# A change to a kernel

A Trainium2 kernel in Tile. Each change is traced through the code before it is run; then its result is given, and at the end why.

## The inputs

From the reference program:

~~~python
D_MODEL = 1024
BATCH = 1
SEQ = 1024
DEPTH = 1
DEC_BATCH = 1
DEC_SEQ = 32
PAST_LEN = 256
CHUNK = 64
N_HEADS_A = 8
HEAD_DIM = 64
WIDTH_A = N_HEADS_A * HEAD_DIM
IDX_HEADS = 4
IDX_DIM = 64
TOPK_MAX = 256
N_GROUPS_B = 4
GROUP_DIM_B = 128
WIDTH_B = N_GROUPS_B * GROUP_DIM_B
GMLP_CHUNK = 128
MIX_WIDTH = WIDTH_A + WIDTH_B
D_FF = 4 * D_MODEL
ROPE_THETA = 10000.0
EPS = 1e-6
Q_BLOCK = 128
SPLIT_SIZES = (WIDTH_A, WIDTH_A, WIDTH_A, IDX_HEADS * IDX_DIM, IDX_DIM, IDX_HEADS, WIDTH_B, WIDTH_B)
IN_WIDTH = 3 * WIDTH_A + IDX_HEADS * IDX_DIM + IDX_DIM + IDX_HEADS + 2 * WIDTH_B
SPLIT_POINTS = (WIDTH_A, 2 * WIDTH_A, 3 * WIDTH_A, 3 * WIDTH_A + IDX_HEADS * IDX_DIM, 3 * WIDTH_A + IDX_HEADS * IDX_DIM + IDX_DIM, 3 * WIDTH_A + IDX_HEADS * IDX_DIM + IDX_DIM + IDX_HEADS, 3 * WIDTH_A + IDX_HEADS * IDX_DIM + IDX_DIM + IDX_HEADS + WIDTH_B)
kernel_name = "hybrid_dsa_gmlp_streaming_step"
_drawn_inputs = setup_inputs
def setup_inputs(seed: int = 0) -> dict:
    key = jax.random.key(seed)
    ks = jax.random.split(key, 24)
    n = jax.random.normal
    f = jnp.float32
    return {
        "x_prompt": n(ks[0], (BATCH, SEQ, D_MODEL), f),
        "x_sample": n(ks[1], (DEC_BATCH, DEC_SEQ, D_MODEL), f),
        "c_prompt": n(ks[2], (BATCH, D_MODEL), f),
        "c_sample": n(ks[3], (DEC_BATCH, D_MODEL), f),
        "cache_k": n(ks[4], (DEPTH, DEC_BATCH, PAST_LEN, N_HEADS_A, HEAD_DIM), f),
        "cache_v": n(ks[5], (DEPTH, DEC_BATCH, PAST_LEN, N_HEADS_A, HEAD_DIM), f),
        "cache_kidx": n(ks[6], (DEPTH, DEC_BATCH, PAST_LEN, IDX_DIM), f),
        "w_ada": n(ks[7], (DEPTH, D_MODEL, 6 * D_MODEL), f) * (0.5 * D_MODEL ** -0.5),
        "b_ada": n(ks[8], (DEPTH, 6 * D_MODEL), f) * 0.01,
        "norm1_g": 1.0 + 0.05 * n(ks[9], (DEPTH, D_MODEL), f),
        "norm2_g": 1.0 + 0.05 * n(ks[10], (DEPTH, D_MODEL), f),
        "w_in": n(ks[11], (DEPTH, D_MODEL, IN_WIDTH), f) * (D_MODEL ** -0.5),
        "q_norm_g": 1.0 + 0.05 * n(ks[12], (DEPTH, HEAD_DIM), f),
        "k_norm_g": 1.0 + 0.05 * n(ks[13], (DEPTH, HEAD_DIM), f),
        "gmlp_ln_g": 1.0 + 0.05 * n(ks[14], (DEPTH, WIDTH_B), f),
        "gmlp_ln_b": 0.01 * n(ks[15], (DEPTH, WIDTH_B), f),
        "gmlp_ws": n(ks[16], (DEPTH, N_GROUPS_B, GMLP_CHUNK, GMLP_CHUNK), f) * (GMLP_CHUNK ** -0.5),
        "gmlp_bs": 1.0 + 0.1 * n(ks[17], (DEPTH, N_GROUPS_B, GMLP_CHUNK), f),
        "w_out": n(ks[18], (DEPTH, MIX_WIDTH, D_MODEL), f) * (MIX_WIDTH ** -0.5),
        "w_ff1": n(ks[19], (DEPTH, D_MODEL, D_FF), f) * (D_MODEL ** -0.5),
        "w_ff2": n(ks[20], (DEPTH, D_FF, D_MODEL), f) * (D_FF ** -0.5),
    }
def setup_inputs(seed=0):
    import zlib
    import numpy as np
    out = dict(_drawn_inputs(seed))
    spreads = {}
    factors = {'b_ada': 3.345, 'q_norm_g': 23.655, 'gmlp_ln_b': 5.706, 'gmlp_bs': 3.674, 'norm2_g': 2.75}
    for name, (base, spread) in spreads.items():
        noise = np.random.default_rng([zlib.crc32(name.encode()), seed]).standard_normal(out[name].shape)
        drawn = base * np.exp(spread * noise) if base else spread * noise
        out[name] = __import__('jax').numpy.asarray(drawn.astype(out[name].dtype))
    for name, factor in factors.items():
        out[name] = (out[name] * factor).astype(out[name].dtype)
    return out
~~~

## The kernel

This version passes the check below.

~~~python
from contextlib import ExitStack
import numpy as np
import concourse.bass as bass
import concourse.tile as tile
from concourse import mybir
from concourse.masks import make_identity
from concourse._compat import with_exitstack
F32 = mybir.dt.float32
F32R = mybir.dt.float32r
BF16 = mybir.dt.bfloat16
F16 = mybir.dt.float16
I32 = mybir.dt.int32
I16 = mybir.dt.int16
U16 = mybir.dt.uint16
AF = mybir.ActivationFunctionType
OP = mybir.AluOpType
AX = mybir.AxisListType
P = 128
D = 1024
KT = D // P
T = 1024
TS = 32
NT = T + TS
PAST = 256
SD = PAST + TS
NH = 8
HD = 64
NB = T // P
FF = 4096
EPS = 1e-6
TOPK = 256
TOPK_S = 72
MASKED = -3.0e38
NEG = -float(2 ** 100)
CW = 352
NCK = 3
CQ, CK, CV, CI, CU, CG = 0, 512, 1024, 1536, 1860, 2372
def blocks():
    return [(b, b * P, P) for b in range(NB)] + [(NB, T, TS)]
def pieces(t0, n):
    out, t = [], t0
    while t < t0 + n:
        c = t // CW
        m = min(t0 + n, (c + 1) * CW) - t
        out.append((c, t - c * CW, t - t0, m))
        t += m
    return out
@with_exitstack
def hybrid_step(ctx: ExitStack, tc: tile.TileContext, i, o):
    nc = tc.nc
    PS = bass.MemoryType.PSUM
    cst = ctx.enter_context(tc.tile_pool(name="cst", bufs=1))
    drm = ctx.enter_context(tc.tile_pool(name="drm", bufs=1, space=bass.MemoryType.DRAM))
    phz = ExitStack()
    psz = phz.enter_context(tc.tile_pool(name="psz", bufs=1, space=PS, reuse_waits="tile"))
    sp = ctx.enter_context(tc.tile_pool(name="sp", bufs=1, reuse_waits="tile"))
    phk = ExitStack()
    wz = phk.enter_context(tc.tile_pool(name="wz", bufs=1, reuse_waits="tile"))
    wk = phk.enter_context(tc.tile_pool(name="wk", bufs=1, reuse_waits="tile"))
    def slot(shape, dt, name):
        return sp.tile(shape, dt, name=name, tag="S", bufs=15)
    def pa(name):
        return psz.tile([P, 512], F32, name=name, tag="A", bufs=4)
    def pb(name):
        return psz.tile([P, 512], F32, name=name, tag="B", bufs=2)
    def tp(name="tp"):
        return psz.tile([P, 512], F32, name=name, tag="C", bufs=2)
    def small(n, name, bufs=4, dt=F32):
        return cst.tile([P, n], dt, name=name, tag=f"sm_{name}", bufs=bufs)
    def p4(name):
        t = wk.tile([P, 2, 512], F32, name=name, tag="P4", bufs=4)
        return t[:, 0, :], t[:, 1, :]
    def k4(shape, dt, name):
        return wk.tile(shape, dt, name=name, tag="K4", bufs=2)
    def r2k(name, n=512, dt=F32):
        return wz.tile([P, n], dt, name=name, tag="RL", bufs=2)
    def rsqrt(x, m, n, name, eng):
        y = small(n, name + "y")
        a = small(n, name + "a")
        eng.tensor_scalar(y.bitcast(I32)[:m], x.bitcast(I32), -0.5, float(0x5F3759DF), op0=OP.mult, op1=OP.add)
        for _ in range(3):
            eng.tensor_tensor(a[:m], y[:m], y[:m], op=OP.mult)
            if eng is nc.vector:
                eng.scalar_tensor_tensor(a[:m], a[:m], -0.5, x, op0=OP.mult, op1=OP.mult)
                eng.scalar_tensor_tensor(y[:m], a[:m], 1.5, y[:m], op0=OP.add, op1=OP.mult)
            else:
                eng.tensor_tensor(a[:m], a[:m], x, op=OP.mult)
                eng.tensor_scalar(a[:m], a[:m], -0.5, 1.5, op0=OP.mult, op1=OP.add)
                eng.tensor_tensor(y[:m], y[:m], a[:m], op=OP.mult)
        return y
    rows = p4("rows")[0][:, :P]
    nc.gpsimd.memset(rows, 0.0)
    for r0, src in ((64, i["c_prompt"]), (72, i["c_sample"]), (0, i["norm1_g"]), (8, i["norm2_g"]), (16, i["b_ada"])):
        nc.sync.dma_start(rows[r0:r0 + src.shape[1] // P], src.rearrange("a (r c) -> (a r) c", c=P))
    nc.sync.dma_start(rows[80:84], i["gmlp_bs"][0])
    ident = cst.tile([P, P], F32, name="ident")
    make_identity(nc, ident)
    identr = cst.tile([P, P], F32R, name="identr")
    nc.vector.tensor_copy(identr, ident)
    pr = tp()
    nc.tensor.transpose(pr[:, :P], rows, ident)
    col = cst.tile([P, 84], F32, name="col")
    nc.vector.tensor_copy(col, pr[:, :84])
    n1c, n2c, bac, bsc = col[:, 0:8], col[:, 8:16], col[:, 16:64], col[:, 80:84]
    silu = cst.tile([P, KT, 32], F32, name="silu")
    nc.gpsimd.memset(silu, 0.0)
    for s in range(2):
        nc.scalar.activation(silu[:, :, s], col[:, 64 + 8 * s:72 + 8 * s], AF.Silu)
    mod = cst.tile([P, 48, 2], F32, name="mod")
    def ada(cc, bank):
        ps = bank("ada")
        for hf in range(2):
            w = slot([P, 4, 512], F32, f"wada{cc}_{hf}")
            nc.sync.dma_start(w, i["w_ada"][0, hf * 512:(hf + 1) * 512, cc * 512:(cc + 1) * 512].rearrange("(k p) c -> p k c", p=P))
            for j in range(4):
                nc.tensor.matmul(ps[32 * j:32 * j + 32, :], silu[:, 4 * hf + j, :], w[:, j, :], start=hf == 0, stop=hf == 1)
        mr = w[:, 0, :]
        nc.scalar.copy(mr, ps)
        pt = pb("adat")
        for c in range(4):
            nc.tensor.transpose(pt[:, c * P:(c + 1) * P], mr[:, c * P:(c + 1) * P], ident)
        m = mod[:, 4 * cc:4 * cc + 4, :]
        nc.vector.tensor_reduce(m, pt.rearrange("p (c j s) -> p c s j", c=4, j=4)[:, :, 0:2, :], AX.X, OP.add)
        nc.vector.tensor_tensor(m, m, bac[:, 4 * cc:4 * cc + 4, None].to_broadcast([P, 4, 2]), op=OP.add)
    def scale_of(sc, g, name):
        a = cst.tile([P, KT, 2], F32, name=name)
        nc.vector.tensor_scalar(a, mod[:, 8 * sc:8 * sc + 8, :], 1.0, None, op0=OP.add)
        nc.vector.tensor_tensor(a, a, g[:, :, None].to_broadcast([P, KT, 2]), op=OP.mult)
        return a
    xin = []
    def load_x(b):
        xs = slot([P, 2, D], F32, f"x{b}")
        if b < NB:
            nc.sync.dma_start(xs, i["x_prompt"][0, b * P:(b + 2) * P, :].rearrange("(a p) d -> p a d", p=P))
        else:
            nc.sync.dma_start(xs[:TS, 0, :], i["x_sample"][0])
        xin.extend([xs[:, 0, :], xs[:, 1, :]])
    def zweights(c0, n):
        w = []
        for k in range(KT):
            raw = wz.tile([P, 512], F32, name="wraw", tag="R2", bufs=3)[:, :n]
            nc.sync.dma_start(raw, i["w_in"][0, k * P:(k + 1) * P, c0:c0 + n])
            ws = wz.tile([P, 2, 512], F32R, name="wsp", tag="W", bufs=8)[:, :, :n]
            nc.scalar.copy(ws[:, 0], raw)
            nc.gpsimd.tensor_tensor(ws[:, 1], raw, ws[:, 0].bitcast(F32), op=OP.subtract)
            w.append(ws)
        return w
    load_x(0)
    wi = zweights(CI, 324)
    for cc in range(4):
        ada(cc, pa)
    a1 = scale_of(1, n1c, "a1")
    for b in range(2, NB + 1, 2):
        load_x(b)
    h = []
    for b, t0, m in blocks():
        s = b // NB
        x = xin[b]
        hb = slot([P, KT, 2, P], F32R, f"h{b}") if b < NB else wk.tile([P, KT, 2, TS], F32R, name="h8")
        h.append(hb)
        jk = r2k("jk", D, BF16)
        ss = small(1, "ss")
        nc.scalar.activation(jk[:m], x[:m], AF.Square, accum_out=ss[:m])
        nc.vector.tensor_scalar(ss[:m], ss[:m], 1.0 / D, EPS, op0=OP.mult, op1=OP.add)
        r = rsqrt(ss[:m], m, 1, "rx", nc.gpsimd)
        nc.vector.tensor_scalar(x[:m], x[:m], r[:m], None, op0=OP.mult)
        hf = k4([P, KT, P], F32, "hf")
        for q in range(2):
            pt = tp("xt")
            for c in range(4):
                nc.tensor.transpose(pt[:, c * P:c * P + m], x[:m, (4 * q + c) * P:(4 * q + c + 1) * P], ident[:m, :m])
            for c in range(4):
                k = 4 * q + c
                nc.vector.tensor_scalar(hf[:, k, :m], pt[:, c * P:c * P + m], a1[:, k, s:s + 1], mod[:, k, s:s + 1], op0=OP.mult, op1=OP.add)
        nc.scalar.copy(hb[:, :, 0, :], hf[:, :, :m])
        nc.gpsimd.tensor_tensor(hb[:, :, 1, :], hf[:, :, :m], hb[:, :, 0, :].bitcast(F32), op=OP.subtract)
    gq = cst.tile([P, 2, HD], F32, name="gq")
    for j, g in enumerate((i["q_norm_g"], i["k_norm_g"])):
        nc.sync.dma_start(gq[:, j, :], g.to_broadcast([P, HD]))
    def table(b, j, name):
        t = wk.tile([P, 2, HD], F32, name=name, tag="TB", bufs=2)
        nc.sync.dma_start(t, i["trig"][:, b])
        if j is not None:
            g = gq[:, j, :]
            nc.gpsimd.tensor_tensor(t[:, 0, :], t[:, 0, :], g, op=OP.mult)
            for d, e in ((0, 32), (32, 0)):
                nc.gpsimd.tensor_tensor(t[:, 1, d:d + 32], t[:, 1, d:d + 32], g[:, e:e + 32], op=OP.mult)
        return t
    def rope(x, t2, tb, m, nh, e2):
        for d, e in ((0, 32), (32, 0)):
            e2.tensor_tensor(t2[:, :, d:d + 32], x[:, :, e:e + 32], tb[:m, 1, None, d:d + 32].to_broadcast([m, nh, 32]), op=OP.mult)
        e2.tensor_tensor(x, x, tb[:m, 0, None, :].to_broadcast([m, nh, HD]), op=OP.mult)
    def twice(x, m, n):
        return x[:, :, None, :].to_broadcast([m, n, 2, HD])
    def heads(x, n=NH):
        return x.rearrange("p (a c) -> p a c", a=n)
    PASSES = ((0, 0), (0, 1), (1, 0))
    def zgroup(w, n, post):
        bl = blocks()
        for g in (bl[0:2], bl[2:4], bl[4:6], bl[6:7], bl[7:9]):
            ps = [pa("z") for _ in g]
            for k in range(KT):
                for p, (b, t0, m) in zip(ps, g):
                    for q, (x, y) in enumerate(PASSES):
                        nc.tensor.matmul(p[:m, :n], h[b][:, k, x, :], w[k][:, y, :], start=k == 0 and q == 0, stop=k == KT - 1 and q == 2)
            for p, (b, t0, m) in zip(ps, g):
                post(b, t0, m, p)
    kist = slot([P, NT + PAST], F32R, "kist")
    wcol = cst.tile([P, NB + 1, 4], F32, name="wcol")
    sc_a = slot([P, 1920], F32, "sc_a")
    sc_b = slot([P, 1920], F32, "sc_b")
    sc_c = slot([P, 384 + SD + 1024 + 256], F32, "sc_c")
    nc.gpsimd.memset(sc_c[:, 384:384 + SD], 0.0)
    lnr = sc_c[:, 384 + SD:384 + SD + 1024].rearrange("p (j c) -> p j c", j=2)
    band = sc_c[:, 384 + SD + 1024:]
    nc.gpsimd.memset(band, 0.0)
    nc.gpsimd.memset(band[0:64, 192:256], NEG)
    score = {7: sc_a[:, 0:1024], 6: sc_a[:, 1024:1920], 5: sc_b[:, 0:768], 4: sc_b[:, 768:1408], 3: sc_b[:, 1408:1920], 2: sc_c[:, 0:384], NB: sc_c[:, 384:384 + SD]}
    def stack_k(dst, src, m, n, name):
        k2 = (wk.tile([P, 1, 2, HD], F32R, name=name, tag="KI", bufs=2) if n == 1 else k4([P, NH, 2, HD], F32R, name))
        nc.scalar.copy(k2[:m, :, 0, :], src)
        nc.gpsimd.tensor_tensor(k2[:m, :, 1, :], src, k2[:m, :, 0, :].bitcast(F32), op=OP.subtract)
        for c in range(0, n, 4):
            pt = tp("kst").bitcast(F32R)
            nn = min(4, n - c)
            for a in range(nn):
                nc.tensor.transpose(pt[:, a * P:a * P + m], k2[:m, c + a].rearrange("p a c -> p (a c)"), identr[:m, :m])
            pt = pt.rearrange("p (a c) -> p a c", c=P)[:, :, :m]
            for a in range(0, nn, 2):
                e = min(2, nn - a)
                nc.scalar.copy(dst(c + a, e), pt[:, a:a + e].bitcast(F32))
    def stack_q(src, m, n, dst):
        for c in range(0, n, 4):
            pt = tp("qst")
            for a in range(4):
                nc.tensor.transpose(pt[:, a * P:a * P + m], src[:, (c + a) * P:(c + a + 1) * P], ident[:m, :m])
            pt = pt.rearrange("p (a c) -> p a c", c=P)[:, :, :m]
            nc.scalar.copy(dst[:, c:c + 4, 0, :m], pt)
            nc.vector.tensor_tensor(dst[:, c:c + 4, 1, :m], pt, dst[:, c:c + 4, 0, :m].bitcast(F32), op=OP.subtract)
    def score_block(b, qs):
        m, k0, n = (P, 0, (b + 1) * P) if b < NB else (TS, T, SD)
        for c0 in range(0, n, 512):
            w = min(512, n - c0)
            acc = score[b][:m, c0:c0 + w]
            for hh in range(4):
                ps = pb("isc")
                for q in range(2):
                    nc.tensor.matmul(ps[:m, :w], qs[:, hh, q, :m], kist[:, k0 + c0:k0 + c0 + w], start=q == 0, stop=q == 1)
                rl = r2k("rl")
                nc.scalar.activation(rl[:m, :w], ps[:m, :w], AF.Relu)
                if hh == 0:
                    nc.vector.tensor_scalar(acc, rl[:m, :w], wcol[:m, b, 0:1], None, op0=OP.mult)
                else:
                    nc.vector.scalar_tensor_tensor(acc, rl[:m, :w], wcol[:m, b, hh:hh + 1], acc, op0=OP.mult, op1=OP.add)
        if b < NB:
            nc.vector.memset(score[b][0:64, n - 64:n], MASKED)
    def post_idx(b, t0, m, ps):
        z, t2 = p4("zi")
        nc.scalar.copy(z[:m, :324], ps[:m, :324])
        nc.vector.tensor_scalar(wcol[:m, b, :], z[:m, 320:324], 1.0 / 16.0, None, op0=OP.mult)
        rope(heads(z[:m, :320], 5), heads(t2[:m, :320], 5), table(b, None, "tbi"), m, 5, nc.vector)
        nc.vector.tensor_tensor(z[:m, 256:320], z[:m, 256:320], t2[:m, 256:320], op=OP.add)
        nc.sync.dma_start(o[4][0, 0, t0:t0 + m, :] if b < NB else o[7][0, 0], z[:m, 256:320])
        k0 = t0 if b < NB else T + PAST
        stack_k(lambda a, e: kist[:, None, k0:k0 + m], z[:m, None, 256:320], m, 1, "ki2")
        if b >= 2:
            qs = k4([P, 4, 2, P], F32R, "qis")
            q2 = p4("qi2")[0]
            nc.vector.tensor_tensor(q2[:m].rearrange("p (a s c) -> p a s c", a=4, s=2), twice(heads(z[:m, :256], 4), m, 4), twice(heads(t2[:m, :256], 4), m, 4), op=OP.add)
            stack_q(q2[:m], m, 4, qs)
            score_block(b, qs)
    for c in range(2):
        ck = p4("cki")[0][:, :HD]
        nc.sync.dma_start(ck, i["cache_kidx"][0, 0, c * P:(c + 1) * P, :])
        stack_k(lambda a, e: kist[:, None, T + c * P:T + (c + 1) * P], ck[:, None, :], P, 1, "cki2")
    zgroup(wi, 324, post_idx)
    kstn = cst.tile([P, NH, TS], F32R, name="kstn")
    qd = drm.tile([T + P, D], F32, name="qd")
    gmd = drm.tile([P, 4, 2, NT], F32, name="gmd")
    def norm_rope(m, ps, tb, name):
        z, t2 = p4(name + "z")
        nc.scalar.copy(z[:m], ps[:m])
        ss = small(NH, "ssh")
        nc.scalar.activation(ps[:m], ps[:m], AF.Square)
        nc.vector.tensor_reduce(ss[:m], heads(ps[:m]), AX.X, OP.add)
        nc.vector.tensor_scalar(ss[:m], ss[:m], 1.0 / HD, EPS, op0=OP.mult, op1=OP.add)
        r = rsqrt(ss[:m], m, NH, "rh", nc.vector)
        rope(heads(z[:m]), heads(t2[:m]), tb, m, NH, nc.gpsimd)
        nc.vector.tensor_tensor(z[:m], z[:m], t2[:m], op=OP.add)
        return z, r[:m, :, None].to_broadcast([m, NH, HD])
    def post_k(b, t0, m, ps):
        x, r = norm_rope(m, ps, table(b, 1, "tbk"), "k")
        nc.vector.tensor_tensor(heads(x[:m]), heads(x[:m]), r, op=OP.mult)
        nc.sync.dma_start((o[2][0, 0, t0:t0 + m] if b < NB else o[5][0, 0]).rearrange("t h d -> t (h d)"), x[:m])
        if b < NB:
            stack_k(lambda a, e: kst[a // 2][:, :, t0:t0 + m], heads(x[:m]), m, NH, "k2")
        else:
            stack_k(lambda a, e: kstn[:, a:a + e, :], heads(x[:m]), m, NH, "k2")
    def post_q(b, t0, m, ps):
        x, r = norm_rope(m, ps, table(b, 0, "tbq"), "q")
        q2 = wk.tile([P, NH, 2, HD], F32, name="q2", tag="P4", bufs=4)
        nc.vector.tensor_tensor(q2[:m], twice(heads(x[:m]), m, NH), twice(r, m, NH), op=OP.mult)
        nc.sync.dma_start(qd[t0:t0 + m], q2[:m].rearrange("p a s c -> p (a s c)"))
    def post_v(b, t0, m, ps):
        v = p4("v")[b % 2]
        nc.scalar.copy(v[:m], ps[:m])
        nc.sync.dma_start((o[3][0, 0, t0:t0 + m] if b < NB else o[6][0, 0]).rearrange("t h d -> t (h d)"), v[:m])
    for j, g in enumerate((i["gmlp_ln_g"], i["gmlp_ln_b"])):
        nc.sync.dma_start(lnr[:, j, :], g.to_broadcast([P, 512]))
    wsT = wk.tile([P, 4, P], F32, name="wsT")
    pt = tp("wst")
    for g in range(4):
        wn = p4("wsn")[0][:, :P]
        nc.sync.dma_start(wn, i["gmlp_ws"][0, g])
        nc.gpsimd.affine_select(wn, wn, pattern=[[-1, P]], compare_op=OP.is_ge, fill=0.0, base=0, channel_multiplier=1)
        nc.tensor.transpose(pt[:, g * P:(g + 1) * P], wn, ident)
    nc.scalar.copy(wsT, pt.rearrange("p (g c) -> p g c", g=4))
    us = []
    def post_u(b, t0, m, ps):
        if b == NB:
            us.append(wk.tile([P, 512], F32, name="u8"))
        else:
            if b % 4 == 0:
                u4 = slot([P, 4, 512], F32, f"u{b}")
                us.extend([u4[:, j] for j in range(4)])
        nc.scalar.activation(us[b][:m], ps[:m], AF.Gelu_apprx_tanh)
    def post_vg(b, t0, m, ps):
        g, x = p4("vg")
        st = small(4, "lst")
        nc.scalar.activation(g[:m], ps[:m], AF.Gelu_apprx_tanh, accum_out=st[:m, 0:1])
        nc.gpsimd.tensor_scalar(st[:m, 1:2], st[:m, 0:1], -1.0 / 512, 0.0, op0=OP.mult, op1=OP.add)
        nc.scalar.activation(x[:m], g[:m], AF.Square, bias=st[:m, 1:2], accum_out=st[:m, 2:3])
        nc.vector.scalar_tensor_tensor(g[:m], g[:m], st[:m, 1:2], lnr[:m, 0, :], op0=OP.add, op1=OP.mult)
        nc.gpsimd.tensor_scalar(st[:m, 2:3], st[:m, 2:3], 1.0 / 512, EPS, op0=OP.mult, op1=OP.add)
        r = rsqrt(st[:m, 2:3], m, 1, "rl", nc.gpsimd)
        nc.gpsimd.tensor_scalar(g[:m], g[:m], r[:m], 0.0, op0=OP.mult, op1=OP.add)
        nc.gpsimd.tensor_tensor(g[:m], g[:m], lnr[:m, 1, :], op=OP.add)
        if b == NB:
            nc.sync.dma_start(o[8][0, 0], g[:m])
        pm = tp("mixp")
        for q in range(4):
            nc.tensor.matmul(pm[:m, q * P:(q + 1) * P], wsT[:m, q, :m], g[:m, q * P:(q + 1) * P], start=True, stop=True)
        for q in range(4):
            nc.scalar.activation(x[:m, q * P:(q + 1) * P], pm[:m, q * P:(q + 1) * P], AF.Identity, bias=bsc[:m, q:q + 1])
        nc.gpsimd.tensor_tensor(x[:m], x[:m], us[b][:m], op=OP.mult)
        pt = tp("gmt")
        for q in range(4):
            nc.tensor.transpose(pt[:, q * P:q * P + m], x[:m, q * P:(q + 1) * P], ident[:m, :m])
        pt = pt.rearrange("p (k c) -> p k c", c=P)[:, :, :m]
        gt = k4([P, 4, 2, P], F32R, "gmt")
        nc.scalar.copy(gt[:, :, 0, :m], pt)
        nc.vector.tensor_tensor(gt[:, :, 1, :m], pt, gt[:, :, 0, :m].bitcast(F32), op=OP.subtract)
        nc.sync.dma_start(gmd[:, :, :, t0:t0 + m], gt[:, :, :, :m].bitcast(F32))
    def find_top(bs, name, act):
        G = len(bs)
        ncol = [score[b].shape[1] for b in bs]
        ks = [TOPK if b < NB else TOPK_S for b in bs]
        cnt, cna, kap, sgn, tr, acc, hi, lo, th = [cst.tile([P, G], F32, name=name + x) for x in ("cnt", "cna", "kap", "sgn", "tr", "acc", "hi", "lo", "th")]
        kc = cst.tile([P, 2, G], F32, name=name + "kc")
        for j in range(G):
            nc.gpsimd.memset(kc[:, 0, j:j + 1], float(ks[j]))
            nc.gpsimd.memset(kc[:, 1, j:j + 1], float(ncol[j] + 1 - 2 * ks[j]))
        if not act:
            nc.gpsimd.memset(hi, 0.0)
            nc.gpsimd.memset(lo, 0.0)
        def count(j, src, op, val):
            jk = r2k(name + "jk", T, BF16)
            nc.vector.tensor_scalar(jk[:, :ncol[j]], src, val, None, op0=op, op1=OP.add, accum_out=cnt[:, j:j + 1])
        for j, b in enumerate(bs):
            count(j, score[b], OP.is_ge, 0.0)
        nc.vector.tensor_tensor(sgn, cnt, kc[:, 0], op=OP.is_lt)
        nc.vector.tensor_tensor(kap, sgn, kc[:, 1], op=OP.mult)
        nc.vector.tensor_tensor(kap, kap, kc[:, 0], op=OP.add)
        nc.vector.tensor_scalar(sgn, sgn, -2.0, 1.0, op0=OP.mult, op1=OP.add)
        ya = slot([P, sum(ncol)], I16, name + "y")
        ys, c = [], 0
        for j, b in enumerate(bs):
            ys.append(ya[:, c:c + ncol[j]])
            c += ncol[j]
            nc.vector.tensor_scalar(score[b], score[b], sgn[:, j:j + 1], None, op0=OP.mult)
            nc.vector.tensor_copy(ys[j], score[b].bitcast(I16)[:, 1::2])
        yield
        def bits(key, n, val):
            if act:
                ts = [val] + [cst.tile([P, G], F32, name=name + f"t{n}") for _ in range(1)]
                ka = cst.tile([P, G], F32, name=name + f"ka{n}")
                dr = cst.tile([P, G], F32, name=name + f"dr{n}")
                for j in range(G):
                    nc.vector.tensor_scalar(ka[:, j:j + 1], kap[:, j:j + 1], -2.0, float(ncol[j] + 1), op0=OP.mult, op1=OP.add)
                nc.vector.memset(ts[n % 2], float(1 << (n - 1)) - 0.5)
                for bit in range(n - 1, -1, -1):
                    t0, t1 = ts[(bit + 1) % 2], ts[bit % 2]
                    for j in range(G):
                        jk = wz.tile([P, T], BF16, name="ajk", tag="JA", bufs=1)
                        nc.scalar.activation(jk[:, :ncol[j]], key[j], AF.Sign, bias=t0[:, j:j + 1], scale=-1.0, accum_out=cna[:, j:j + 1])
                        nc.scalar.activation(dr[:, j:j + 1], cna[:, j:j + 1], AF.Sign, bias=ka[:, j:j + 1], scale=-1.0)
                        nc.scalar.activation(t1[:, j:j + 1], dr[:, j:j + 1], AF.Identity, bias=t0[:, j:j + 1], scale=2.0 ** (bit - 1))
                return
            for bit in range(n - 1, -1, -1):
                nc.vector.tensor_scalar(tr, val, float(1 << bit), None, op0=OP.add)
                for j in range(G):
                    count(j, key[j], OP.is_ge, tr[:, j:j + 1])
                nc.vector.tensor_tensor(acc, cnt, kap, op=OP.is_ge)
                nc.vector.scalar_tensor_tensor(val, acc, float(1 << bit), val, op0=OP.mult, op1=OP.add)
        bits(ys, 15, hi)
        for j in range(G):
            count(j, ys[j], OP.is_gt, hi[:, j:j + 1])
        nc.vector.tensor_tensor(kap, kap, cnt, op=OP.subtract)
        for j, b in enumerate(bs):
            nc.vector.scalar_tensor_tensor(ys[j].bitcast(U16), ys[j], hi[:, j:j + 1], score[b].bitcast(U16)[:, 0::2], op0=OP.is_equal, op1=OP.mult)
        bits([y.bitcast(U16) for y in ys], 16, lo)
        mh, ml = [cst.tile([P, G], I32, name=name + x) for x in ("mh", "ml")]
        nc.vector.tensor_copy(mh, hi)
        nc.vector.tensor_copy(ml, lo)
        nc.vector.scalar_tensor_tensor(mh, mh, 16, ml, op0=OP.logical_shift_left, op1=OP.bitwise_or)
        nc.vector.tensor_tensor(th, mh.bitcast(F32), sgn, op=OP.mult)
        for j, b in enumerate(bs):
            nc.vector.tensor_scalar(score[b], score[b], sgn[:, j:j + 1], None, op0=OP.mult)
            count(j, score[b], OP.is_gt, th[:, j:j + 1])
        rest = cst.tile([P, G], F32, name=name + "rest")
        nc.vector.tensor_tensor(rest, kc[:, 0], cnt, op=OP.subtract)
        for j, b in enumerate(bs):
            t = th[:, j:j + 1]
            n = ncol[j]
            eq = r2k("eq", T, F16)[:, :n]
            rk = r2k("rk", T, F16)[:, :n]
            nc.vector.tensor_scalar(eq, score[b], t, None, op0=OP.is_equal)
            nc.vector.tensor_tensor_scan(rk, eq, eq, 0.0, op0=OP.add, op1=OP.bypass)
            nc.vector.scalar_tensor_tensor(eq, rk, rest[:, j:j + 1], eq, op0=OP.is_gt, op1=OP.mult)
            nc.vector.scalar_tensor_tensor(score[b], score[b], t, eq, op0=OP.is_lt, op1=OP.add)
            nc.gpsimd.tensor_scalar(score[b], score[b], NEG, 0.0, op0=OP.mult, op1=OP.add)
    searches = [find_top([2, 3, 4, 5, NB], "tb", False), find_top([7, 6], "ta", True)]
    for f in searches:
        next(f)
    zgroup(zweights(CV, 512), 512, post_v)
    zgroup(zweights(CU, 512), 512, post_u)
    zgroup(zweights(CG, 512), 512, post_vg)
    for cc in range(4, 12):
        ada(cc, pb)
    a2 = scale_of(4, n2c, "a2")
    for f in searches:
        next(f, None)
    zgroup(zweights(CQ, 512), 512, post_q)
    kst = [slot([P, 2, T], F32R, f"kst{j}") for j in range(4)]
    zgroup(zweights(CK, 512), 512, post_k)
    kstc = slot([P, NH, PAST], F32R, "kstc")
    for c in range(2):
        ck = p4("ck")[0]
        nc.sync.dma_start(ck, i["cache_k"][0, 0, c * P:(c + 1) * P].rearrange("t h d -> t (h d)"))
        stack_k(lambda a, e: kstc[:, a:a + e, c * P:(c + 1) * P], heads(ck), P, NH, "ck2")
    phk.close()
    phz.close()
    rp = ctx.enter_context(tc.tile_pool(name="rp", bufs=1, reuse_waits="tile"))
    pha = ExitStack()
    psa = pha.enter_context(tc.tile_pool(name="psa", bufs=1, space=PS, reuse_waits="tile"))
    wa = pha.enter_context(tc.tile_pool(name="wa", bufs=1, reuse_waits="tile"))
    phr = ExitStack()
    att = phr.enter_context(tc.tile_pool(name="att", bufs=1, side="right", reuse_waits="tile"))
    def bank(name, tag, bufs):
        return psa.tile([P, 512], F32, name=name, tag=tag, bufs=bufs)
    def tp(name):
        return bank(name, "Q", 1)
    v_sb = []
    for j in range(2):
        v = slot([P, 4, 512], F32, f"v{j}")
        nc.sync.dma_start(v, o[3][0, 0, j * 512:(j + 1) * 512].rearrange("(k p) h d -> p k (h d)", p=P))
        v_sb.append(v)
    vd = slot([P, 3, 512], F32, "vd")
    nc.sync.dma_start(vd[:, 0:2, :], i["cache_v"][0, 0].rearrange("(k p) h d -> p k (h d)", p=P))
    nc.sync.dma_start(vd[:TS, 2, :], o[6][0, 0].rearrange("t h d -> t (h d)"))
    attn = [(att.tile([P, 2, NT], F32R, name=f"attn{j}") if j < 2 else slot([P, 2, NT], F32R, f"attn{j}")) for j in range(4)]
    def attention(b):
        m, t0, n = (P, b * P, (b + 1) * P) if b < NB else (TS, T, SD)
        bias = band[:, 256 - n:] if b < 2 else score[b]
        kts = [(k, min(P, n - k * P)) for k in range((n + P - 1) // P)]
        qn = slot([P, D], F32, "qn")
        nc.sync.dma_start(qn[:m], qd[t0:t0 + m])
        qs = wa.tile([P, NH, 2, P], F32R, name="qs", tag="QS", bufs=2)
        stack_q(qn[:m], m, NH, qs)
        for pr in range(4):
            pts = []
            for j in range(2):
                hh = 2 * pr + j
                lg = wa.tile([P, T], F32, name="lg", tag="LG", bufs=4)
                st = small(5, "ast", bufs=8)
                nch = (n + 511) // 512
                for c in range(nch):
                    w = min(512, n - c * 512)
                    ps = bank("lgp", "L", 3)
                    for q in range(2):
                        if b < NB:
                            nc.tensor.matmul(ps[:m, :w], qs[:, hh, q, :m], kst[hh // 2][:, hh % 2, c * 512:c * 512 + w], start=q == 0, stop=q == 1)
                        else:
                            nc.tensor.matmul(ps[:m, :PAST], qs[:, hh, q, :m], kstc[:, hh, :], start=q == 0, stop=q == 1)
                    if b == NB:
                        for q in range(2):
                            nc.tensor.matmul(ps[:m, PAST:SD], qs[:, hh, q, :m], kstn[:, hh, :], start=q == 0, stop=q == 1)
                    nc.vector.tensor_tensor_reduce(lg[:m, c * 512:c * 512 + w], ps[:m, :w], bias[:m, c * 512:c * 512 + w], 1.0, -3.0e38, OP.add, OP.max, st[:m, c:c + 1])
                if nch == 2:
                    nc.vector.tensor_tensor(st[:m, 0:1], st[:m, 0:1], st[:m, 1:2], op=OP.max)
                nc.vector.tensor_scalar(st[:m, 2:3], st[:m, 0:1], -(HD ** -0.5), None, op0=OP.mult)
                nc.scalar.activation(lg[:m, :n], lg[:m, :n], AF.Exp, bias=st[:m, 2:3], scale=HD ** -0.5, accum_out=st[:m, 3:4])
                rc = st[:, 4:5]
                nc.vector.reciprocal(rc[:m], st[:m, 3:4])
                nc.gpsimd.tensor_scalar(lg[:m, :n], lg[:m, :n], rc[:m], 0.0, op0=OP.mult, op1=OP.add)
                pT = wa.tile([P, NB, P], F32, name="pT", tag="PT", bufs=4)
                for c in range(0, len(kts), 4):
                    pt = bank("ppt", "T", 2)
                    g = kts[c:c + 4]
                    for k, w in g:
                        nc.tensor.transpose(pt[:w, (k - c) * P:(k - c) * P + m], lg[:m, k * P:k * P + w], ident[:m, :m])
                    full = [k for k, w in g if w == P]
                    if full:
                        (nc.vector.tensor_copy if j else nc.scalar.copy)(pT[:, c:c + len(full), :m], pt[:, :len(full) * P].rearrange("p (k c) -> p k c", c=P)[:, :, :m])
                    for k, w in g:
                        if w < P:
                            nc.scalar.copy(pT[:w, k, :m], pt[:w, (k - c) * P:(k - c) * P + m])
                pts.append(pT)
            ps = bank("pv", "V", 2)
            for k, w in kts:
                for j in range(2):
                    hh = 2 * pr + j
                    vv = (v_sb[k // 4][:w, k % 4] if b < NB else vd[:w, k])[:, hh * HD:(hh + 1) * HD]
                    nc.tensor.matmul(ps[64 * j:64 * j + 64, :m], vv, pts[j][:w, k, :m], start=k == 0, stop=k == len(kts) - 1)
            at = attn[pr][:, :, t0:t0 + m]
            nc.scalar.copy(at[:, 0], ps[:, :m])
            nc.vector.tensor_tensor(at[:, 1], ps[:, :m], at[:, 0].bitcast(F32), op=OP.subtract)
    for b in (0, 1, 2, 3, 4, 5, NB, 6, 7):
        attention(b)
    pha.close()
    phf = ExitStack()
    psf = phf.enter_context(tc.tile_pool(name="psf", bufs=1, space=PS, reuse_waits="tile"))
    wf = phf.enter_context(tc.tile_pool(name="wf", bufs=1, reuse_waits="tile"))
    wn = phf.enter_context(tc.tile_pool(name="wn", bufs=1, reuse_waits="tile"))
    def mm(name="mm"):
        return psf.tile([P, 512], F32, name=name, tag="mm", bufs=6)
    def tp(name="tp"):
        return psf.tile([P, 512], F32, name=name, tag="tp", bufs=2)
    def spans(c):
        t0, t1 = c * CW, (c + 1) * CW
        return [(s, a - t0, e - a) for s, a, e in ((0, t0, min(t1, T)), (1, max(t0, T), t1)) if e > a]
    gm = []
    for j in range(4):
        gm.append(slot([P, 2, NT], F32R, f"gm{j}"))
        nc.sync.dma_start(gm[j].bitcast(F32), gmd[:, j])
    def mix_at(k, c):
        return (gm[k - 4] if k >= 4 else attn[k])[:, :, c * CW:(c + 1) * CW]
    x2 = [None] * 4
    def xk(k, t0, n):
        if x2[k // 2] is None:
            x2[k // 2] = slot([P, 2, NT], F32, f"x2_{k}")
        return x2[k // 2][:, k % 2, t0:t0 + n]
    def x_col(n):
        x = wf.tile([P, NB + 1, P], F32, name="xc", tag="XC", bufs=2)
        nc.sync.dma_start(x[:, 0:NB, :], i["x_prompt"][0, :, n * P:(n + 1) * P].rearrange("(b p) c -> p b c", p=P))
        nc.sync.dma_start(x[:TS, NB, :], i["x_sample"][0, :, n * P:(n + 1) * P])
        return x
    def x_chunk(n, x, c):
        pt = tp("xt")
        for b, t0, m in blocks():
            a, e = max(t0, c * CW), min(t0 + m, (c + 1) * CW)
            if e > a:
                nc.tensor.transpose(pt[:, a - c * CW:e - c * CW], x[a - t0:e - t0, b, :], ident[a - t0:e - t0, a - t0:e - t0])
        nc.scalar.copy(xk(n, c * CW, CW), pt[:, :CW])
    def gated(part, k, c, ps):
        for s, a, n in spans(c):
            y = xk(k, c * CW + a, n)
            nc.vector.scalar_tensor_tensor(y, ps[:, a:a + n], mod[:, 8 * part + k, s:s + 1], y, op0=OP.mult, op1=OP.add)
    def wsplit(src, rearr, a, b, name, eng):
        raw = rp.tile([P, a, b], F32, name=name + "r", tag="R4", bufs=2)
        nc.sync.dma_start(raw, src.rearrange(rearr, p=P))
        ws = wf.tile([P, 2, a, b], F32R, name=name, tag="W8", bufs=4)
        nc.scalar.copy(ws[:, 0], raw)
        eng.tensor_tensor(ws[:, 1], raw, ws[:, 0].bitcast(F32), op=OP.subtract)
        return ws
    ones = wn.tile([P, P], F32, name="ones")
    nc.gpsimd.memset(ones, 1.0)
    h2 = [[None] * 3 for _ in range(NCK)]
    def norm2(c):
        acc = wn.tile([P, CW], F32, name="acc", tag="NA", bufs=1)
        for k in range(KT):
            x = xk(k, c * CW, CW)
            if k == 0:
                nc.scalar.activation(acc, x, AF.Square)
            else:
                sq = wn.tile([P, CW], F32, name="sq", tag="NS", bufs=2)
                nc.scalar.activation(sq, x, AF.Square)
                nc.vector.tensor_tensor(acc, acc, sq, op=OP.add)
        ps = tp("ssq")
        nc.tensor.matmul(ps[:, :CW], ones, acc, start=True, stop=True)
        ms = wn.tile([P, CW], F32, name="ms", tag="NR", bufs=3)
        nc.vector.tensor_scalar(ms, ps[:, :CW], 1.0 / D, EPS, op0=OP.mult, op1=OP.add)
        y = wn.tile([P, CW], F32, name="ry", tag="NR", bufs=3)
        t = wn.tile([P, CW], F32, name="rt", tag="NR", bufs=3)
        nc.vector.tensor_scalar(y.bitcast(I32), ms.bitcast(I32), -0.5, float(0x5F3759DF), op0=OP.mult, op1=OP.add)
        for _ in range(3):
            nc.vector.tensor_tensor(t, y, y, op=OP.mult)
            nc.vector.scalar_tensor_tensor(t, t, -0.5, ms, op0=OP.mult, op1=OP.mult)
            nc.vector.scalar_tensor_tensor(y, t, 1.5, y, op0=OP.add, op1=OP.mult)
        for k in range(KT):
            if k % 3 == 0:
                h2[c][k // 3] = slot([P, 3, 2, CW], F32R, f"hh{c}_{k // 3}")
            hk = h2[c][k // 3][:, k % 3]
            f = wn.tile([P, CW], F32, name="hf2", tag="NH", bufs=2)
            for s, a, n in spans(c):
                nc.vector.scalar_tensor_tensor(f[:, a:a + n], xk(k, c * CW + a, n), a2[:, k, s:s + 1], y[:, a:a + n], op0=OP.mult, op1=OP.mult)
                nc.scalar.activation(f[:, a:a + n], f[:, a:a + n], AF.Identity, bias=mod[:, 24 + k, s:s + 1])
            nc.scalar.copy(hk[:, 0, :], f)
            nc.gpsimd.tensor_tensor(hk[:, 1, :], f, hk[:, 0, :].bitcast(F32), op=OP.subtract)
    KO = (4, 5, 6, 7, 0, 1, 2, 3)
    for ns in ((0, 1, 2), (3, 4), (5, 6, 7)):
        for n in ns:
            x = x_col(n)
            for c in range(NCK):
                x_chunk(n, x, c)
        ws = {n: wsplit(i["w_out"][0, :, n * P:(n + 1) * P], "(k p) c -> p k c", KT, P, "wo", nc.gpsimd) for n in ns}
        for c in range(NCK):
            for n in ns:
                ps = mm("wo")
                for k in KO:
                    for q, (x, y) in enumerate(PASSES):
                        nc.tensor.matmul(ps[:, :CW], ws[n][:, x, k, :], mix_at(k, c)[:, y, :], start=k == KO[0] and q == 0, stop=k == KO[-1] and q == 2)
                gated(2, n, c, ps)
            if ns[-1] == KT - 1:
                norm2(c)
    GH = 2
    NG = FF // (GH * P)
    phr.close()
    wr = phf.enter_context(tc.tile_pool(name="wr", bufs=1, side="right", reuse_waits="tile"))
    def ff1(ns):
        ws = {n: wsplit(i["w_ff1"][0, :, n * P:(n + 1) * P], "(k p) c -> p k c", KT, P, "w1", nc.vector) for n in ns}
        hid = {n: slot([P, 2, NT], F32R, f"hid{n}") for n in ns}
        for c in range(NCK):
            for n in ns:
                ps = mm("f1")
                for k in range(KT):
                    for q, (x, y) in enumerate(PASSES):
                        nc.tensor.matmul(ps[:, :CW], ws[n][:, x, k, :], h2[c][k // 3][:, k % 3, y, :], start=k == 0 and q == 0, stop=k == KT - 1 and q == 2)
                r = wr.tile([P, CW], F32, name="rel", tag="RE", bufs=3)
                nc.scalar.activation(r, ps[:, :CW], AF.Relu)
                hi = hid[n][:, 0, c * CW:(c + 1) * CW]
                nc.scalar.activation(hi, r, AF.Square)
                nc.gpsimd.tensor_tensor(r, r, r, op=OP.mult)
                nc.gpsimd.tensor_tensor(hid[n][:, 1, c * CW:(c + 1) * CW], r, hi.bitcast(F32), op=OP.subtract)
        return hid
    def emit(n):
        for b0 in range(0, NB + 1, 4):
            pt = tp("yt")
            ot = wr.tile([P, 4, P], F32, name="ot", tag="OT", bufs=4)
            for b in range(b0, min(b0 + 4, NB + 1)):
                m = P if b < NB else TS
                nc.tensor.transpose(pt[:m, (b - b0) * P:(b - b0 + 1) * P], xk(n, b * P, m), ident)
            if b0 < NB:
                nc.scalar.copy(ot, pt.rearrange("p (b c) -> p b c", c=P))
                nc.sync.dma_start(o[0][0, b0 * P:(b0 + 4) * P, n * P:(n + 1) * P].rearrange("(b p) c -> p b c", p=P), ot)
            else:
                nc.scalar.copy(ot[:TS, 0, :], pt[:TS, :P])
                nc.sync.dma_start(o[1][0, :, n * P:(n + 1) * P], ot[:TS, 0, :])
    def ff2(g, hids):
        for n4 in range(KT // 4):
            w = wsplit(i["w_ff2"][0, g * GH * P:(g + 1) * GH * P, n4 * 512:(n4 + 1) * 512], "(k p) c -> p k c", GH, 512, "w2", nc.vector)
            for nn in range(4):
                n = 4 * n4 + nn
                for c in range(NCK):
                    ps = mm("f2")
                    for k in range(GH):
                        for q, (x, y) in enumerate(PASSES):
                            nc.tensor.matmul(ps[:, :CW], w[:, x, k, nn * P:(nn + 1) * P], hids[k][:, y, c * CW:(c + 1) * CW], start=k == 0 and q == 0, stop=k == GH - 1 and q == 2)
                    gated(5, n, c, ps)
                if g == NG - 1:
                    emit(n)
    hids = ff1((0, 1, 2))
    for g in range(NG):
        if g and g + 1 < NG:
            hids.update(ff1((2 * g + 2,)))
        ff2(g, [hids[2 * g], hids[2 * g + 1]])
        if g + 1 < NG:
            hids.update(ff1((2 * g + 3,)))
    phf.close()
_INS = ['x_prompt', 'x_sample', 'c_prompt', 'c_sample', 'cache_k', 'cache_v', 'cache_kidx', 'w_ada', 'b_ada', 'norm1_g', 'norm2_g', 'w_in', 'q_norm_g', 'k_norm_g', 'gmlp_ln_g', 'gmlp_ln_b', 'gmlp_ws', 'gmlp_bs', 'w_out', 'w_ff1', 'w_ff2']
_OUTS = [((1, T, D), 'float32'), ((1, TS, D), 'float32'), ((1, 1, T, NH, HD), 'float32'), ((1, 1, T, NH, HD), 'float32'), ((1, 1, T, HD), 'float32'),
         ((1, 1, TS, NH, HD), 'float32'), ((1, 1, TS, NH, HD), 'float32'), ((1, 1, TS, HD), 'float32'), ((1, 1, TS, 512), 'float32')]
def _trig():
    half = HD // 2
    inv = np.power(np.float32(10000.0), -np.arange(half, dtype=np.float32) / np.float32(half)).astype(np.float32)
    pos = np.zeros((P, NB + 1), np.float32)
    pos[:, :NB] = np.arange(T, dtype=np.float32).reshape(NB, P).T
    pos[:TS, NB] = PAST + np.arange(TS)
    ang = (pos[:, :, None] * inv).astype(np.float32).astype(np.float64)
    c, s = np.cos(ang), np.sin(ang)
    return np.stack([np.concatenate([c, c], -1), np.concatenate([-s, s], -1)], 2).astype(np.float32)
def kernel(**inputs):
    import concourse.bacc as _bacc
    import concourse.tile as _tile
    from concourse.bass_utils import run_bass_kernel_spmd as _run
    nc = _bacc.Bacc("TRN2", target_bir_lowering=False, num_devices=1)
    arrays, i = {}, {}
    for name in _INS + ["trig"]:
        a = np.ascontiguousarray(inputs[name] if name != "trig" else _trig())
        arrays[f"in_{name}_dram"] = a
        i[name] = nc.dram_tensor(f"in_{name}_dram", a.shape, mybir.dt.from_np(a.dtype), kind="ExternalInput").ap()
    o = [nc.dram_tensor(f"out_{n}_dram", s, mybir.dt.from_np(np.dtype(d)), kind="ExternalOutput").ap() for n, (s, d) in enumerate(_OUTS)]
    with _tile.TileContext(nc, schedule_with_timeline_sim=True) as tc:
        hybrid_step(tc, i, o)
    r = _run(nc, [arrays], core_ids=[0])
    return tuple(r.results[0][f"out_{n}_dram"] for n in range(len(_OUTS)))
~~~

## The check

Each version is built for the chip and then run in the instruction-level simulator with its race detector on. The run must end, and the outputs must be finite and agree with the reference within bounds. A version can fail by a data race, a semaphore race, a deadlock, NaN or inf, wrong values, a read of memory that it has not written, or a refusal by the build. The simulator fills memory that was never written with NaN and refuses most reads of bytes that still belong to an earlier tile. Tile gives a tile its slot at its first write; tiles of one tag take their slots in the order in which the code first writes them, while other ready work may be reordered; a deadlock over slots is found when the kernel is built.

## Change 1, to the kernel above

~~~diff
--- before.py
+++ after.py
@@ -182,14 +182,14 @@
         nc.sync.dma_start(t, i["trig"][:, b])
         if j is not None:
             g = gq[:, j, :]
-            nc.gpsimd.tensor_tensor(t[:, 0, :], t[:, 0, :], g, op=OP.mult)
+            nc.vector.tensor_tensor(t[:, 0, :], t[:, 0, :], g, op=OP.mult)
             for d, e in ((0, 32), (32, 0)):
-                nc.gpsimd.tensor_tensor(t[:, 1, d:d + 32], t[:, 1, d:d + 32], g[:, e:e + 32], op=OP.mult)
+                nc.vector.tensor_tensor(t[:, 1, d:d + 32], t[:, 1, d:d + 32], g[:, e:e + 32], op=OP.mult)
         return t
-    def rope(x, t2, tb, m, nh, e2):
+    def rope(x, t2, tb, m, nh, e2, e3):
         for d, e in ((0, 32), (32, 0)):
             e2.tensor_tensor(t2[:, :, d:d + 32], x[:, :, e:e + 32], tb[:m, 1, None, d:d + 32].to_broadcast([m, nh, 32]), op=OP.mult)
-        e2.tensor_tensor(x, x, tb[:m, 0, None, :].to_broadcast([m, nh, HD]), op=OP.mult)
+        e3.tensor_tensor(x, x, tb[:m, 0, None, :].to_broadcast([m, nh, HD]), op=OP.mult)
     def twice(x, m, n):
         return x[:, :, None, :].to_broadcast([m, n, 2, HD])
     def heads(x, n=NH):
@@ -258,7 +258,7 @@
         z, t2 = p4("zi")
         nc.scalar.copy(z[:m, :324], ps[:m, :324])
         nc.vector.tensor_scalar(wcol[:m, b, :], z[:m, 320:324], 1.0 / 16.0, None, op0=OP.mult)
-        rope(heads(z[:m, :320], 5), heads(t2[:m, :320], 5), table(b, None, "tbi"), m, 5, nc.vector)
+        rope(heads(z[:m, :320], 5), heads(t2[:m, :320], 5), table(b, None, "tbi"), m, 5, nc.vector, nc.vector)
         nc.vector.tensor_tensor(z[:m, 256:320], z[:m, 256:320], t2[:m, 256:320], op=OP.add)
         nc.sync.dma_start(o[4][0, 0, t0:t0 + m, :] if b < NB else o[7][0, 0], z[:m, 256:320])
         k0 = t0 if b < NB else T + PAST
@@ -285,7 +285,7 @@
         nc.vector.tensor_reduce(ss[:m], heads(ps[:m]), AX.X, OP.add)
         nc.vector.tensor_scalar(ss[:m], ss[:m], 1.0 / HD, EPS, op0=OP.mult, op1=OP.add)
         r = rsqrt(ss[:m], m, NH, "rh", nc.vector)
-        rope(heads(z[:m]), heads(t2[:m]), tb, m, NH, nc.gpsimd)
+        rope(heads(z[:m]), heads(t2[:m]), tb, m, NH, nc.gpsimd, nc.vector if name == "k" else nc.gpsimd)
         nc.vector.tensor_tensor(z[:m], z[:m], t2[:m], op=OP.add)
         return z, r[:m, :, None].to_broadcast([m, NH, HD])
     def post_k(b, t0, m, ps):
@@ -433,9 +433,11 @@
     for f in searches:
         next(f)
     zgroup(zweights(CV, 512), 512, post_v)
+    for cc in range(4, 8):
+        ada(cc, pb)
     zgroup(zweights(CU, 512), 512, post_u)
     zgroup(zweights(CG, 512), 512, post_vg)
-    for cc in range(4, 12):
+    for cc in range(8, 12):
         ada(cc, pb)
     a2 = scale_of(4, n2c, "a2")
     for f in searches:
@@ -551,7 +553,7 @@
             x2[k // 2] = slot([P, 2, NT], F32, f"x2_{k}")
         return x2[k // 2][:, k % 2, t0:t0 + n]
     def x_col(n):
-        x = wf.tile([P, NB + 1, P], F32, name="xc", tag="XC", bufs=2)
+        x = wf.tile([P, NB + 1, P], F32, name="xc", tag="XC", bufs=1)
         nc.sync.dma_start(x[:, 0:NB, :], i["x_prompt"][0, :, n * P:(n + 1) * P].rearrange("(b p) c -> p b c", p=P))
         nc.sync.dma_start(x[:TS, NB, :], i["x_sample"][0, :, n * P:(n + 1) * P])
         return x
@@ -566,10 +568,10 @@
         for s, a, n in spans(c):
             y = xk(k, c * CW + a, n)
             nc.vector.scalar_tensor_tensor(y, ps[:, a:a + n], mod[:, 8 * part + k, s:s + 1], y, op0=OP.mult, op1=OP.add)
-    def wsplit(src, rearr, a, b, name, eng):
+    def wsplit(src, rearr, a, b, name, eng, extra=False):
         raw = rp.tile([P, a, b], F32, name=name + "r", tag="R4", bufs=2)
         nc.sync.dma_start(raw, src.rearrange(rearr, p=P))
-        ws = wf.tile([P, 2, a, b], F32R, name=name, tag="W8", bufs=4)
+        ws = wr.tile([P, 2, a, b], F32R, name=name, tag="E", bufs=1) if extra else wf.tile([P, 2, a, b], F32R, name=name, tag="W8", bufs=4)
         nc.scalar.copy(ws[:, 0], raw)
         eng.tensor_tensor(ws[:, 1], raw, ws[:, 0].bitcast(F32), op=OP.subtract)
         return ws
@@ -577,7 +579,7 @@
     nc.gpsimd.memset(ones, 1.0)
     h2 = [[None] * 3 for _ in range(NCK)]
     def norm2(c):
-        acc = wn.tile([P, CW], F32, name="acc", tag="NA", bufs=1)
+        acc = wn.tile([P, CW], F32, name="acc", tag="NA", bufs=3)
         for k in range(KT):
             x = xk(k, c * CW, CW)
             if k == 0:
@@ -585,7 +587,7 @@
             else:
                 sq = wn.tile([P, CW], F32, name="sq", tag="NS", bufs=2)
                 nc.scalar.activation(sq, x, AF.Square)
-                nc.vector.tensor_tensor(acc, acc, sq, op=OP.add)
+                (nc.gpsimd if k < 5 else nc.vector).tensor_tensor(acc, acc, sq, op=OP.add)
         ps = tp("ssq")
         nc.tensor.matmul(ps[:, :CW], ones, acc, start=True, stop=True)
         ms = wn.tile([P, CW], F32, name="ms", tag="NR", bufs=3)
@@ -628,15 +630,15 @@
     phr.close()
     wr = phf.enter_context(tc.tile_pool(name="wr", bufs=1, side="right", reuse_waits="tile"))
     def ff1(ns):
-        ws = {n: wsplit(i["w_ff1"][0, :, n * P:(n + 1) * P], "(k p) c -> p k c", KT, P, "w1", nc.vector) for n in ns}
-        hid = {n: slot([P, 2, NT], F32R, f"hid{n}") for n in ns}
+        ws = {n: wsplit(i["w_ff1"][0, :, n * P:(n + 1) * P], "(k p) c -> p k c", KT, P, "w1", nc.vector, n == 2) for n in ns}
+        hid = {n: wr.tile([P, 2, NT], F32R, name=f"hid{n}", tag="E", bufs=1) if n == FF // P - 1 else slot([P, 2, NT], F32R, f"hid{n}") for n in ns}
         for c in range(NCK):
             for n in ns:
                 ps = mm("f1")
                 for k in range(KT):
                     for q, (x, y) in enumerate(PASSES):
                         nc.tensor.matmul(ps[:, :CW], ws[n][:, x, k, :], h2[c][k // 3][:, k % 3, y, :], start=k == 0 and q == 0, stop=k == KT - 1 and q == 2)
-                r = wr.tile([P, CW], F32, name="rel", tag="RE", bufs=3)
+                r = wr.tile([P, CW], F32, name="rel", tag="RE", bufs=2)
                 nc.scalar.activation(r, ps[:, :CW], AF.Relu)
                 hi = hid[n][:, 0, c * CW:(c + 1) * CW]
                 nc.scalar.activation(hi, r, AF.Square)
@@ -644,38 +646,41 @@
                 nc.gpsimd.tensor_tensor(hid[n][:, 1, c * CW:(c + 1) * CW], r, hi.bitcast(F32), op=OP.subtract)
         return hid
     def emit(n):
+        ot = (wf if n % 2 else wr).tile([P, NB + 1, P], F32, name="ot", tag="XC" if n % 2 else "OT", bufs=1)
         for b0 in range(0, NB + 1, 4):
             pt = tp("yt")
-            ot = wr.tile([P, 4, P], F32, name="ot", tag="OT", bufs=4)
             for b in range(b0, min(b0 + 4, NB + 1)):
                 m = P if b < NB else TS
                 nc.tensor.transpose(pt[:m, (b - b0) * P:(b - b0 + 1) * P], xk(n, b * P, m), ident)
             if b0 < NB:
-                nc.scalar.copy(ot, pt.rearrange("p (b c) -> p b c", c=P))
-                nc.sync.dma_start(o[0][0, b0 * P:(b0 + 4) * P, n * P:(n + 1) * P].rearrange("(b p) c -> p b c", p=P), ot)
+                nc.scalar.copy(ot[:, b0:b0 + 4], pt.rearrange("p (b c) -> p b c", c=P))
+                if n == KT - 1 or b0 == 4:
+                    f0 = b0 if n == KT - 1 else 0
+                    nc.sync.dma_start(o[0][0, f0 * P:(b0 + 4) * P, n * P:(n + 1) * P].rearrange("(b p) c -> p b c", p=P), ot[:, f0:b0 + 4])
             else:
-                nc.scalar.copy(ot[:TS, 0, :], pt[:TS, :P])
-                nc.sync.dma_start(o[1][0, :, n * P:(n + 1) * P], ot[:TS, 0, :])
-    def ff2(g, hids):
+                nc.scalar.copy(ot[:TS, NB, :], pt[:TS, :P])
+                nc.sync.dma_start(o[1][0, :, n * P:(n + 1) * P], ot[:TS, NB, :])
+    def ff2(gs):
+        ks = [(g, k) for g in gs for k in range(GH)]
         for n4 in range(KT // 4):
-            w = wsplit(i["w_ff2"][0, g * GH * P:(g + 1) * GH * P, n4 * 512:(n4 + 1) * 512], "(k p) c -> p k c", GH, 512, "w2", nc.vector)
+            w = {g: wsplit(i["w_ff2"][0, g * GH * P:(g + 1) * GH * P, n4 * 512:(n4 + 1) * 512], "(k p) c -> p k c", GH, 512, "w2", nc.vector) for g in gs}
             for nn in range(4):
                 n = 4 * n4 + nn
                 for c in range(NCK):
                     ps = mm("f2")
-                    for k in range(GH):
+                    for g, k in ks:
                         for q, (x, y) in enumerate(PASSES):
-                            nc.tensor.matmul(ps[:, :CW], w[:, x, k, nn * P:(nn + 1) * P], hids[k][:, y, c * CW:(c + 1) * CW], start=k == 0 and q == 0, stop=k == GH - 1 and q == 2)
+                            nc.tensor.matmul(ps[:, :CW], w[g][:, x, k, nn * P:(nn + 1) * P], hids[GH * g + k][:, y, c * CW:(c + 1) * CW], start=(g, k) == ks[0] and q == 0, stop=(g, k) == ks[-1] and q == 2)
                     gated(5, n, c, ps)
-                if g == NG - 1:
+                if gs[-1] == NG - 1:
                     emit(n)
     hids = ff1((0, 1, 2))
-    for g in range(NG):
-        if g and g + 1 < NG:
+    for g in range(NG - 1):
+        if g:
             hids.update(ff1((2 * g + 2,)))
-        ff2(g, [hids[2 * g], hids[2 * g + 1]])
-        if g + 1 < NG:
-            hids.update(ff1((2 * g + 3,)))
+        ff2([g] if g < NG - 2 else [g, g + 1]) if g < NG - 2 else None
+        hids.update(ff1((2 * g + 3,)))
+    ff2([NG - 2, NG - 1])
     phf.close()
 _INS = ['x_prompt', 'x_sample', 'c_prompt', 'c_sample', 'cache_k', 'cache_v', 'cache_kidx', 'w_ada', 'b_ada', 'norm1_g', 'norm2_g', 'w_in', 'q_norm_g', 'k_norm_g', 'gmlp_ln_g', 'gmlp_ln_b', 'gmlp_ws', 'gmlp_bs', 'w_out', 'w_ff1', 'w_ff2']
 _OUTS = [((1, T, D), 'float32'), ((1, TS, D), 'float32'), ((1, 1, T, NH, HD), 'float32'), ((1, 1, T, NH, HD), 'float32'), ((1, 1, T, HD), 'float32'),
~~~

### Trace

1. Hunks in order.
   - `table`: gain multiplies move from gpsimd to vector (tag TB, `gq`).
   - `rope`: new `e3` for the cosine product; vector for "k".
   - `ada(4..7)` moves between `post_v` and `post_u` (tag S, PSUM tag B, `mod`).
   - `x_col`: tag XC 2 -> 1.
   - `wsplit`: `extra` places the tile in `wr` tag E.
   - `norm2`: NA 1 -> 3; adds for k < 5 on gpsimd.
   - `ff1`: w1 of n == 2 in E, hid31 in E, RE 3 -> 2.
   - `emit`: one `ot` per n, in OT or XC, with DMAs merged.
   - `ff2(gs)`: the last two groups join in one PSUM group; the loop is rewritten.

2. `table` and `rope`. All operands (`t`, `gq`, `z`, `t2`, `tb`) are SBUF F32, starting at partition 0, so both engines may take them. The two products in `t2` on gpsimd read x; `e3.tensor_tensor(x, x, ...)` on vector then overwrites x. That write-after-read crosses engines, and Tile tracks tile accesses and emits the wait. The later `z += t2` likewise waits on gpsimd. Closed.

3. `ada(4..7)` early. Does S have room? After `next(f)`: h0..h7 make 8, sc_a/b/c make 3, the two `ya` make 2: 13. `kist` is released after the last `score_block`. `w` for hf = 0 and 1 takes the other two, 15. u0 and u4 then wait for ada releases, which depend only on PE, scalar and its DMA. h8 lies in wk. `mod[:, 16:32]` is first read later, in `gated(2)` and norm2's bias. Closed.

4. Space. `wr` before: RE 3 x 1408 + OT 4 x 2048 = 12416 B. After: RE 2816 + OT 4608 + E max(8192, 8448) = 15872 B. `att` held 2 x 8448 = 16896 B on that same side and is closed before `wr` opens. On the left XC loses 4608 and NA gains 2816, a net drop. It fits.

5. XC bufs=1. x of n is read by three `x_chunk` calls, whose reads do not depend on a later x; x(n+1) then gets the slot. The `ot` tiles of odd n come after all xc. `wr` exists before the first `extra=True` call. Closed.

6. norm2. k=1..4 add on gpsimd, 5..7 on vector, all SBUF, all on one `acc`; tracked dependencies order them. Closed.

7. emit. n=0: b0=0 copies into `ot[:, 0:4]`, b0=4 into 4:8, then a DMA with f0=0 covers 0:8; b0=8 copies `ot[:TS, 8]` and stores it. n=7: b0=0 stores 0:4, b0=4 stores 4:8. Every byte stored was written. Closed.

8. ff2 indices. NG=16. g=0: `ff2([0])` reads hid0, hid1; then ff1(3). g=1: ff1(4), ff2([1]) on 2, 3, ff1(5). g=13: ff1(28), ff2([13]) on 26, 27, ff1(29). g=14: ff1(30), no ff2, ff1(31). Last, ff2([14, 15]) on 28..31, start at (14,0) and q=0, stop at (15,1) and q=2. The sums are complete; `emit` runs once per n.

9. S slots in the FF phase. x2 takes 4 (k//2 = 0..3), live to the end. `hh{c}_{k//3}` takes 3 x 3 = 9, read by every ff1 up to n=31. That is 13 of `bufs=15`. gm and attn2/3 are done by then. So two hid tiles fit at once, yet `ff1((0, 1, 2))` makes three: hid0, hid1, hid2. How does the old code get through? hid0 and hid1 take slots 14 and 15. hid2's first write is `nc.scalar.activation(hi, r, AF.Square)` and waits for a slot; its `r` stays in RE, since Square and the gpsimd multiply still have to use it. With RE=3: n2c0 keeps one; n0c1 and n1c1 pass through the others; n2c1 keeps a second; n0c2 and n1c2 pass through the third; n2c2 takes it. hid0 and hid1 are complete, ff2(0) runs on free mm banks, hid0 and hid1 are released, and hid2 gets its slot. The old count was exactly enough.

10. The same with RE=2:
   - c=0: r(n0), r(n1) pass; r(n2) takes a buffer, and its Square waits for a sixteenth S slot.
   - c=1: r(n0), r(n1) pass one after another through the other buffer; r(n2) takes it and waits on hid2 as well.
   - c=2: r(n0) needs a buffer; both are held.

   Tiles of a tag are first written in code order, so r(n0, c=2) cannot go before r(n2, c=1). Thus hid0[:, :, 704:1056] is never written.

11. Can anything else free a slot? hid0 is released only after ff2([0]), whose c=2 matmuls read `hids[0][:, y, 704:1056]`, unwritten. hid1 is the same. x2 is read by `emit`. hh tiles are read by `ff1((3,))` and on, whose hid3 comes after hid2 in tag S and whose `r` comes after r(n0, c=2) in tag RE. Does E help? It holds w1 of n=2; hid2 itself uses `slot(...)`, because only n == 31 goes to E. Nothing breaks the cycle: hid2 waits for release of hid0/hid1, that for ff2([0]), that for r(n0, c=2), that for r(n2, c=0), and that for hid2.

12. The other tight places, for comparison. ff1(4) alone: r(c0) and r(c1) hold RE, c2 stays in one of six mm banks, and ff2([1]) goes on with hid2 and hid3 complete, so RE=2 would do there. ff1(30): hid28 and hid29 are live, hid30 waits; ff1(31)'s three mm banks plus one make 4 of 6, its matmuls end the use of hh, and hid30 gets a slot. Only the opening three-wide ff1 is stuck.

13. Weighing. The engine moves, emit and the ff2 merge close. The slot cycle in `ff1((0, 1, 2))` does not depend on timing: 16 S tiles against 15, with the escape through RE cut from three to two. The forecast is a deadlock over slots, found when the kernel is built.

Verdict before the run: it deadlocks (chance of passing: 6 in 100).

### Result

The version deadlocked.

~~~text
DeadlockException: Deadlock detected!
Tile hid2_8102 (needed by I-8190, InstActivation from kernel.py::644) is waiting for a slot of tag 'S' of pool 'sp' (bufs=15); all of that tag's slots are held by hh0_0_7699, hh0_1_7715, hh0_2_7731, hh1_0_7859, hh1_1_7875, hh1_2_7891, hh2_0_8022, hh2_1_8044, hh2_2_8066, hid0_8100, hid1_8101, x2_0_6990, x2_2_7031, x2_4_7324, x2_6_7533.
Tile w1r_8985 (needed by I-8986, InstDMACopy from kernel.py::573) is waiting for a slot of tag 'R4' of pool 'rp' (bufs=2); all of that tag's slots are held by w2r_8775, w2r_8880.
Tile w2_8777 (needed by I-8778, InstTensorCopy from kernel.py::575) is waiting for a slot of tag 'W8' of pool 'wf' (bufs=4); all of that tag's slots are held by w1_8585, w1_8681, w2_8375, w2_8480.
Tile rel_8308 (needed by I-8309, InstActivation from kernel.py::642) is waiting for a slot of tag 'RE' of pool 'wr' (bufs=2); all of that tag's slots are held by rel_8188, rel_8278.
If the tiles on a line above must be live at the same time, raise bufs= for their tag or give some of them another tag.
  line 708, in kernel: with _tile.TileContext(nc, schedule_with_timeline_sim=True) as tc:
~~~

## Trying a fix

Steps 10 and 11 found this. `rel_8188` and `rel_8278` are n=2's first two buffers, held for `hid2_8102`; `rel_8308` is r(n0, c=2). The `W8` and `R4` waits are downstream. A third `RE` buffer must return, and only `bufs=2` on `rel` needs undoing.

~~~diff
--- before.py
+++ after.py
@@ -639,5 +639,5 @@
                     for q, (x, y) in enumerate(PASSES):
                         nc.tensor.matmul(ps[:, :CW], ws[n][:, x, k, :], h2[c][k // 3][:, k % 3, y, :], start=k == 0 and q == 0, stop=k == KT - 1 and q == 2)
-                r = wr.tile([P, CW], F32, name="rel", tag="RE", bufs=2)
+                r = wr.tile([P, CW], F32, name="rel", tag="RE", bufs=3)
                 nc.scalar.activation(r, ps[:, :CW], AF.Relu)
                 hi = hid[n][:, 0, c * CW:(c + 1) * CW]
~~~

With three buffers, hid0 and hid1 finish, `ff2([0])` runs and hid2 gets a slot. `wr` becomes 4224 + 4608 + 8448 = 17280 B, 384 above `att`, but the left side fell by 1792 B, so the total stays 1408 B under the old peak. At the end r(30) holds all three while 31's products wait in three of six mm banks, and hh still frees. A hidden second fault is the remaining risk. Chance of passing: 89 in 100.

The patched version passed the check.

The pass confirms that the third `RE` buffer is enough and that the enlarged `wr` fits. It also bears out that the `W8` and `R4` waits were downstream. It does not test any hunk alone, and the patched version was not run on a chip. The patch cures the fault without adding order, and gives up the 1408 B that the change saved on `RE`. That a third buffer "must return" was too strict. By the code, running the loop over `n` outside the loop over `c` in `ff1` would also complete hid0 and hid1 before n=2's temporaries hold both `RE` buffers; that was not run.

## Why change 1 failed

The deciding rule, from the check's statement, is that a tile gets its slot at its first write and that tiles of one tag are first written in code order. A temporary held for a destination without a slot therefore keeps its buffer, and once every buffer of its tag is held in this way, later temporaries of that tag are blocked. Before the change the kernel had the same 15 S slots and the same third hid tile waiting; the spare `RE` buffer protected these lines.

On a chip. The build stops while the instructions are being ordered, so no program exists and nothing reaches a chip.

The trace in hindsight. The forecast was right. Steps 9 to 11 decided it. The patched version's pass agrees with step 9's account of how the earlier code got through, with the third RE buffer as the escape. It keeps the engine moves, the early `ada`, tag E, `emit` and the joined `ff2`, so the conclusions of steps 2, 3 and 5 to 8 are borne out together for the simulator. Step 4's space total was for RE=2; with RE=3 the tiles fit as well. Step 12 is not tested for RE=2, since the patched version has three buffers there too. Step 3 is too narrow where it says that the ada releases "depend only on PE, scalar and its DMA": `pt` keeps its tag `B` bank until `nc.vector.tensor_reduce` has read it, so later `w` releases also wait for the vector engine; the step's conclusion stands. The trace named no second fault.

To carry over. When a change lowers `bufs` of a temporary tag, or adds a destination tile that must wait for a slot, count the temporaries held by a destination tile that is itself waiting for a slot, and check that one buffer remains wherever freeing that slot needs another temporary of the same tag.
